# A change to a kernel

A Trainium2 kernel in Tile for eight cores. Each change is traced through the code before it is run; then its result is given, and at the end why.

## The inputs

From the reference program:

~~~python
D_MODEL = 2048
BATCH = 1
SEQ = 256
DEPTH = 1
CHUNK = 64
EPS = 1e-6
SSM_D_INNER = 2048
SSM_HEAD_DIM = 64
SSM_HEADS = SSM_D_INNER // SSM_HEAD_DIM
SSM_GROUPS = 4
SSM_HEADS_PER_GROUP = SSM_HEADS // SSM_GROUPS
SSM_STATE = 128
SSM_CONV = 4
SSD_CHUNK = 64
SSM_CONV_DIM = SSM_D_INNER + 2 * SSM_GROUPS * SSM_STATE
ATTN_HEADS = 16
ATTN_HEAD_DIM = 128
ATTN_D = ATTN_HEADS * ATTN_HEAD_DIM
IDX_HEADS = 16
IDX_HEAD_DIM = 64
TOPK_MAX = 256
ATTN_SCALE = ATTN_HEAD_DIM ** -0.5
IDX_SCALE = (IDX_HEAD_DIM ** -0.5) * (IDX_HEADS ** -0.5)
N_BRANCHES = 2
IN_SPLITS = (
    SSM_D_INNER,
    SSM_CONV_DIM,
    SSM_HEADS,
    ATTN_D,
    ATTN_D,
    ATTN_D,
    ATTN_D,
    IDX_HEADS * IDX_HEAD_DIM,
    IDX_HEAD_DIM,
    IDX_HEADS,
    N_BRANCHES * D_MODEL,
)
D_IN = sum(IN_SPLITS)
BRANCH_IN = SSM_D_INNER + ATTN_D
kernel_name = "hybrid_ssd_dsa_gated_block"
_drawn_inputs = setup_float32
def setup_float32(seed: int = 0) -> dict:
    key = jax.random.key(0)
    ks = jax.random.split(key, 14)
    f32 = jnp.float32
    x = jax.random.normal(ks[0], (BATCH, SEQ, D_MODEL), f32)
    w_in = jax.random.normal(ks[1], (DEPTH, D_MODEL, D_IN), f32) * D_MODEL ** -0.5
    conv_w = jax.random.normal(ks[2], (DEPTH, SSM_CONV, SSM_CONV_DIM), f32) * SSM_CONV ** -0.5
    conv_b = jax.random.normal(ks[3], (DEPTH, SSM_CONV_DIM), f32) * 0.02
    dt0 = jnp.exp(jax.random.uniform(ks[4], (DEPTH, SSM_HEADS), f32, np.log(1e-3), np.log(1e-1)))
    dt_bias = dt0 + jnp.log(-jnp.expm1(-dt0))
    a_log = jnp.log(jax.random.uniform(ks[5], (DEPTH, SSM_HEADS), f32, 1.0, 16.0))
    d_skip = 1.0 + 0.1 * jax.random.normal(ks[6], (DEPTH, SSM_HEADS), f32)
    gn_m = 1.0 + 0.02 * jax.random.normal(ks[7], (DEPTH, SSM_D_INNER), f32)
    gate_bias = 0.02 * jax.random.normal(ks[8], (DEPTH, N_BRANCHES * D_MODEL), f32)
    w_branch = jax.random.normal(ks[9], (DEPTH, BRANCH_IN, D_MODEL), f32) * (BRANCH_IN // N_BRANCHES) ** -0.5
    w_out = jax.random.normal(ks[10], (DEPTH, D_MODEL, D_MODEL), f32) * D_MODEL ** -0.5
    norm_in = 1.0 + 0.02 * jax.random.normal(ks[11], (DEPTH, D_MODEL), f32)
    norm_final = 1.0 + 0.02 * jax.random.normal(ks[12], (D_MODEL,), f32)
    return {"x": x, "w_in": w_in, "conv_w": conv_w, "conv_b": conv_b, "dt_bias": dt_bias,
            "a_log": a_log, "d_skip": d_skip, "gn_m": gn_m, "gate_bias": gate_bias,
            "w_branch": w_branch, "w_out": w_out, "norm_in": norm_in, "norm_final": norm_final}
def setup_float32(seed=0):
    import zlib
    import numpy as np
    out = dict(_drawn_inputs(seed))
    spreads = {}
    factors = {'conv_b': 13.696,
     'gn_m': 85.09,
     'gate_bias': 8.0,
     'norm_in': 3.484,
     'norm_final': 24.634,
     'd_skip': 49.142}
    for name, (base, spread) in spreads.items():
        noise = np.random.default_rng([zlib.crc32(name.encode()), seed]).standard_normal(out[name].shape)
        drawn = base * np.exp(spread * noise) if base else spread * noise
        out[name] = __import__('jax').numpy.asarray(drawn.astype(out[name].dtype))
    for name, factor in factors.items():
        out[name] = (out[name] * factor).astype(out[name].dtype)
    return out
def setup_inputs():
    return {k: jnp.asarray(v).astype(jnp.bfloat16) for k, v in setup_float32(0).items()}
~~~

## The kernel

This version passes the check below. Parts that the changes do not touch are left out, as marked.

~~~python
from contextlib import ExitStack
import numpy as np
import ml_dtypes
from concourse import mybir, bass
from concourse.masks import make_identity
BF = mybir.dt.bfloat16
F32 = mybir.dt.float32
ALU = mybir.AluOpType
ACT = mybir.ActivationFunctionType
AX = mybir.AxisListType
GROUPS = [list(range(8))]
NEG = -1e30
ATTN_SCALE = 128 ** -0.5
SHARD = ("core_a", "core_b", "hbm")
C_Z, C_X, C_B, C_C, C_DT = 0, 2048, 4096, 4608, 5120
C_Q, C_K, C_V, C_GA = 5152, 7200, 9248, 11296
C_QI, C_KI, C_GM, C_GB = 13344, 14368, 14448, 16496
def input_shard_spec():
    return {
        "x": (None, None, SHARD),
        "norm_in": (None, SHARD),
        "w_branch": (None, None, SHARD),
        "w_out": (None, None, SHARD),
        "gn_m": (None, SHARD),
        "dt_bias": (None, SHARD),
        "a_log": (None, SHARD),
        "d_skip": (None, SHARD),
        "norm_final": (SHARD,),
    }
# ... lines 30 to 44 left out
        hh, g = divmod(i, 2)
# ... lines 46 to 53 left out
def _visible():
    rows = []
    for r in range(8):
        for t in list(range(64 + 8 * r, 72 + 8 * r)) + list(range(128 + 16 * r, 144 + 16 * r)):
            rows.append(np.where(np.arange(256) < (t // 64 + 1) * 64, 0.0, NEG))
    return np.stack(rows).astype(ml_dtypes.bfloat16)
def kernel(tc, ins, outs):
# ... lines 61 to 63 left out
    const_d = nc.inline_tensor(const_np, name="consts")
    vis_d = nc.inline_tensor(_visible(), name="vis")
    with ExitStack() as es:
        P = es.enter_context(tc.sbuf_pool(name="sb", bufs=1))
        W = es.enter_context(tc.sbuf_pool(name="wk", bufs=2))
        W8 = es.enter_context(tc.sbuf_pool(name="w8", bufs=9))
        PS = es.enter_context(tc.psum_pool(name="ps", bufs=6))
        PT = es.enter_context(tc.psum_pool(name="pt", bufs=2))
        def ps_tile(shape):
            return PS.tile([128, 512], F32, name="mm")[: shape[0], : shape[1]]
        def tpose(out_dtype):
            t = PT.tile([128, 512], F32, name="tp")[:]
            return t.bitcast(BF) if out_dtype == BF else t
        def w8():
            return W8.tile([128, 16, 256], BF, name="w8")
        qown = P.tile([128, 8, 24], BF, name="qown")
        bcA = P.tile([128, 8, 256], BF, name="bcA")
        bias0 = P.tile([128, 128], BF, name="bias0")
        bias1 = P.tile([128, 256], BF, name="bias1")
        ssall = P.tile([128, 8, 2], F32, name="ssall")
        ymA = [P.tile([128, 8, 256], BF, name=f"ymA{j}") for j in range(2)]
        yaA = P.tile([128, 8, 512], BF, name="yaA")
        mgA = [[P.tile([128, 8, 128], BF, name=f"mgA{t}{c}") for c in range(2)] for t in range(2)]
        finA = [P.tile([128, 8, 256], BF, name=f"finA{t}") for t in range(2)]
        xTs = [P.tile([128, 8, 256], BF, name=f"xT{j}") for j in range(2)]
        ssX = P.tile([128, 9, 2], F32, name="ssX")
        ssE = [P.tile([128, 17], F32, name=f"ssE{t}") for t in range(2)]
        ssA = [s[:, 0:16].rearrange("p (r o) -> p r o", o=2) for s in ssE]
        t1 = P.tile([128, 2, 2, 128], F32, name="t1")
        wrm = t1[:].rearrange("p a b c -> p (a b c)").bitcast(BF)[:, 0:512]
        nc.vector.memset(wrm, 0.0)
        ident = P.tile([128, 128], BF, name="ident")
        make_identity(nc, ident[:])
        ident = ident[:]
# ... lines 98 to 102 left out
        kA = P.tile([64, 8, 32], F32, name="kA")
        wA = P.tile([16, 8, 24], F32, name="wA")
        dA = P.tile([128, 8, 8], F32, name="dA")
        kT = P.tile([128, 2, 256], BF, name="kTi")
        for h in range(2):
            nc.vector.memset(kT[64 - 64 * h:128 - 64 * h, h, :], 0.0)
        wMl = P.tile([128, 2, 128], BF, name="wMl")
        nc.vector.memset(wMl[:, :, 112:128], 0.0)
        shared = [*xTs, ssX, kA, wA, dA, kT, qown, bcA, bias0, bias1, ssall, *ymA, yaA, *mgA[0], *mgA[1], *finA, *ssE]
        cc = es.enter_context(tc.collective(replica_groups=GROUPS, shared_outs=[s[:] for s in shared], sems=22))
        es.enter_context(tc.manual_schedule())
        def gather(k, *pairs, **pat):
            pat = pat or {"repeat": "R p f -> S p R f"}
            inc = sum(cc.remote_dma_broadcast_einops(dst, src, remote_sem=cc.sems[k], **pat) for dst, src in pairs)
            cc.wait_inc(cc.sems[k], inc, acquire=[dst for dst, _ in pairs])
        pw = PT.tile([128, 512], F32, name="tp")
        def warm_up(n):
            for _ in range(n):
                nc.tensor.matmul(pw[:], lhsT=wrm[:, 0:128], rhs=wrm, start=True, stop=True)
        xres = P.tile([128, 2, 256], BF, name="xres")
        gcol = P.tile([128, 2], BF, name="gcol")
        cst = P.tile([128, const_np.shape[1]], BF, name="cst")
        nc.vector.memset(cst[:, off["selh"][0]:], 0.0)
        nc.scalar.dma_start(out=xres[:], in_=x[0].rearrange("(t p) d -> p t d", p=128))
        with nc.allow_non_contiguous_dma(reason="per-channel scalars"):
            nc.scalar.dma_start(out=gcol[:], in_=ins["norm_in"][0].rearrange("(k p) -> p k", p=128))
        pid = nc.sync.partition_id()
        warm = P.tile([128, 1], F32, name="warm")
        nc.scalar.activation(warm[:], t1[:, 0, 0, 0:1], ACT.Tanh)
        def C(name, rows=128):
            o, n = off[name]
            return cst[:rows, o:o + n]
        wv = w_in[0].rearrange("(k p) c -> p k c", p=128)
        queue = []
        def stream(out, in_, small=False, after=None):
            d = nc.sync.dma_start(out=out, in_=in_)
            if small:
                return
            if after is None and len(queue) >= 4:
                after = queue[-4]
            if after is not None:
                tc.add_manual_dep(d.ins, after.ins.name,
                                  mybir.DependencyInfo(mybir.DependencyClass.Sync, mybir.DependencyReason.DATA), reason="loads in flight")
            queue.append(d)
        def load_k(t, src, split):
            step = 16 // split
            for s in range(split):
                stream(t[:, s * step:(s + 1) * step, :], src[:, s * step:(s + 1) * step, :])
            return t
        def load_w(o):
            return load_k(w8(), wv[:, :, bass.ds(o, 256)], 4)
        wX, wZ = w8(), w8()
        by_parity = [slice(8 * i + j, 8 * i + j + 7, 2) for j in range(2) for i in range(2)]
        def load_part(w, o, s, after=None):
            stream(w[:, by_parity[s], :], wv[:, by_parity[s], bass.ds(pid * 256 + o, 256)], after=after)
        load_part(wX, C_X, 0)
        load_part(wX, C_X, 1)
        q = nc.gpsimd
        rows1 = P.tile([120, 128], BF, name="rows1")
        rows2 = P.tile([128, 128], BF, name="rows2")
        q.memset(rows2[:], 0.0)
        warm_up(4)
        gT = P.tile([128, 2], F32, name="gT")
        nc.vector.tensor_copy(gT[:], gcol[:])
        ssx = P.tile([128, 2], F32, name="ssx")
        junk = P.tile([128, 2, 256], BF, name="junk")
        turned = [ps_tile([128, 256]).bitcast(BF)[:, 0:256] for _ in range(2)]
        mine = [P.tile([128, 256], BF, name=f"xTm{j}") for j in range(2)]
# ... lines 171 to 184 left out
        tc.add_manual_dep(odd.ins, queue[1].ins.name,
# ... lines 186 to 190 left out
        load_part(wX, C_X, 3, odd)
        stream(wMl[:, :, 0:80], wv[:, bass.ds(pid * 2, 2), C_KI:C_KI + 80], small=True)
        stream(wMl[:, :, 80:112], wv[:, bass.ds(pid * 2, 2), C_DT:C_DT + 32], small=True)
        load_part(wZ, C_Z, 2)
        load_part(wZ, C_Z, 3)
        wQ = load_w(pid * 256 + C_Q)
        wQI = load_k(P.tile([128, 16, 128], BF, name="wQI"), wv[:, :, bass.ds(pid * 128 + C_QI, 128)], 4)
        mhalf = P.tile([128, 2], F32, name="mhalf")
        q.memset(mhalf[:], -0.5)
        def rsqrt(out, total):
            nc.gpsimd.tensor_tensor(out, total, mhalf[:, :total.shape[1]], ALU.pow)
        rss = P.tile([128, 2], F32, name="rss")
        nc.vector.tensor_reduce(rss[:], ssX[:].rearrange("p r o -> p o r"), AX.X, ALU.add)
        rsqrt(rss[:], rss[:])
        hv = P.tile([128, 10], BF, name="hv")
# ... lines 206 to 211 left out
        vis = P.tile([24, 256], BF, name="vis_sb")
        q.dma_start(out=vis[:], in_=vis_d[bass.ds(pidp * 24, 24), :])
        ones = P.tile([128, 128], BF, name="ones")
        q.memset(ones[:], 1.0)
        u = P.tile([128, 3, 260], F32, name="u")
        q.memset(u[:, :, 0:4], 0.0)
        a3 = P.tile([128, 2, 128], BF, name="a3")
        wown = P.tile([128, 24], BF, name="wown")
        selw = P.tile([128, 4, 128], BF, name="selw")
        rel = P.tile([128, 4, 256], BF, name="rel")
        for pad in (a3, wown, selw, rel):
            q.memset(pad[:], 0.0)
        low = off["selh"][0]
        stream(cst[:, 0:low], const_d[:, 0:low], small=True)
        stream(cst[0:16, low:], const_d[0:16, low:], small=True)
        wK = load_w(pid * 256 + C_K)
        wBC = load_k(P.tile([128, 16, 128], BF, name="wBC"), wv[:, :, bass.ds((pid % 2) * 512 + (pid // 2) * 128 + C_B, 128)], 4)
        wVv = load_w(pid * 256 + C_V)
        wGA = load_w(pid * 256 + C_GA)
        wG = [load_w(pid * 256 + C_GM)]
        def xT(k, t0=0, t1=256):
            return xTs[k % 2][:, k // 2, t0:t1]
        def split2(cols, n):
            parts = P.tile([128, 2, 2], BF, name=f"{n}_s")
            nc.vector.tensor_copy(parts[:, 0, :], cols)
            nc.vector.tensor_tensor(parts[:, 1, :], cols, parts[:, 0, :], ALU.subtract)
            return parts
        def spread(parts):
            ps = ps_tile([128, 256])
            for t in range(2):
                for i in range(2):
                    nc.tensor.matmul(ps[:, t * 128:(t + 1) * 128], lhsT=parts[:, i, t:t + 1].to_broadcast([128, 128]), rhs=ident,
                                     start=i == 0, stop=i == 1)
            return ps
        def proj(w, c0, m, tok0=0, mid=None):
            ps = ps_tile([m, 256 - tok0])
            mid = {8: mid} if callable(mid) else mid or {}
            for k in range(16):
                if k in mid:
                    mid[k]()
                nc.tensor.matmul(ps, lhsT=w[:, k, c0:c0 + m], rhs=xT(k, tok0), start=k == 0, stop=k == 15)
            return ps
        def half2(ps, w, parity):
            for i in range(2):
                for c in range(2):
                    for k in range(8 * i + parity, 8 * i + parity + 7, 2):
                        nc.tensor.matmul(ps[c], lhsT=w[:, k, c * 128:(c + 1) * 128], rhs=xT(k), start=k == 0, stop=k == 15)
        def proj2(w, mids=()):
            ps = [ps_tile([128, 256]) for _ in range(2)]
            for kq in range(4):
                if kq in mids:
                    mids[kq]()
                for c in range(2):
                    for k in range(4 * kq, 4 * kq + 4):
                        nc.tensor.matmul(ps[c], lhsT=w[:, k, c * 128:(c + 1) * 128], rhs=xT(k), start=k == 0, stop=k == 15)
            return ps
        def normed_half(ps):
            half = W.tile([128, 256], F32, name="half")
            nc.vector.scalar_tensor_tensor(half[:], ps, 0.5, rb[:], ALU.mult, ALU.mult)
            return half
        def tanh(a):
            th = W.tile([128, 256], F32, name="th")
            nc.scalar.activation(th[:], a, ACT.Tanh)
            return th
        def silu_of(o, th, half):
            nc.vector.scalar_tensor_tensor(o[:], th[:], 1.0, half, ALU.add, ALU.mult)
        psX = [ps_tile([128, 256]) for _ in range(2)]
        psZ = [ps_tile([128, 256]) for _ in range(2)]
# ... lines 280 to 282 left out
        cw = P.tile([128, 4, 3], F32, name="cw")
        cbias = P.tile([128, 3], F32, name="cbias")
        rb = P.tile([128, 256], F32, name="rb")
        gbias = P.tile([128, 2, 2], F32, name="gbias")
        gn = P.tile([128, 2], F32, name="gn")
        hvf = P.tile([128, 10], F32, name="hvf")
        pidv = nc.vector.partition_id()
        def params():
            ps1 = tpose(BF)
            nc.tensor.transpose(ps1[:, 0:120], rows1[:], ident[0:120, 0:120])
            cwv = ps1[:, 0:96].rearrange("p (k b) -> p k b", b=24)
            nc.vector.tensor_scalar(cw[:, :, 0:2], cwv[:, :, bass.ds(pidv * 2, 2)], 0.5, None, ALU.mult)
            bcb = (pidv % 2) * 4 + pidv // 2 + 16
            nc.vector.tensor_scalar(cw[:, :, 2:3], cwv[:, :, bass.ds(bcb, 1)], 0.5, None, ALU.mult)
            nc.vector.tensor_scalar(cbias[:, 0:2], ps1[:, bass.ds(pidv * 2 + 96, 2)], 0.5, None, ALU.mult)
            nc.vector.tensor_scalar(cbias[:, 2:3], ps1[:, bass.ds(bcb + 96, 1)], 0.5, None, ALU.mult)
        rparts = split2(rss[:], "rsd")
        def rows():
            ps = spread(rparts)
            nc.vector.tensor_copy(rb[:], ps)
            ps2 = tpose(BF)
            nc.tensor.transpose(ps2[:, 0:128], rows2[:], ident)
            nc.vector.tensor_scalar(gbias[:], ps2[:, 0:32].rearrange("p (b c) -> p b c", c=16)[:, :, bass.ds(pidv * 2, 2)], 0.5, None, ALU.mult)
            nc.vector.tensor_copy(gn[:], ps2[:, 32:34])
        dtb, dcol = hvf[:, 0:4], hvf[:, 8:10]
        acc = [P.tile([128, 256], F32, name=f"acc{i}") for i in range(3)]
        cv = [P.tile([128, 256], BF, name=f"cv{i}") for i in range(3)]
        def conv_in(i, ps):
            nc.vector.tensor_tensor(u[:, i, 4:260], ps, rb[:], ALU.mult)
            nc.scalar.activation(acc[i][:], u[:, i, 4:260], ACT.Identity, scale=cw[:, 3, i:i + 1], bias=cbias[:, i:i + 1])
        def tap_x(i, k):
            prod = W.tile([128, 256], F32, name="prod")
            nc.scalar.activation(prod[:], u[:, i, 1 + k:257 + k], ACT.Copy, scale=cw[:, k, i:i + 1])
            nc.gpsimd.tensor_tensor(acc[i][:], acc[i][:], prod[:], ALU.add)
        def tap(i, k):
            nc.vector.scalar_tensor_tensor(acc[i][:], u[:, i, 1 + k:257 + k], cw[:, k, i:i + 1], acc[i][:], ALU.mult, ALU.add)
        params()
        rows()
        half2(psX, wX, 1)
        nc.vector.tensor_copy(hvf[:], hv[:])
        psM = ps_tile([128, 512])
        for j in range(2):
            nc.tensor.matmul(psM[:, 0:256], lhsT=wMl[:, j, :], rhs=mine[j][:], start=j == 0, stop=j == 1)
# ... lines 326 to 329 left out
        kpart = P.tile([64, 256], F32, name="kpart")
        wpart = P.tile([128, 8, 24], F32, name="wpart")
        dpart = P.tile([128, 8, 2, 4], F32, name="dpart")
# ... lines 333 to 343 left out
        aneg = P.tile([128, 4], F32, name="aneg")
        nc.scalar.activation(aneg[:], hvf[:, 4:8], ACT.Exp)
        conv_in(0, psX[0])
        conv_in(1, psX[1])
        ksum = P.tile([64, 32], F32, name="ksum")
        kmine = P.tile([64, 32], BF, name="kmine")
        nc.vector.tensor_reduce(ksum[:], kA[:].rearrange("p r f -> p f r"), AX.X, ALU.add)
        nc.vector.tensor_tensor(kmine[:], ksum[:], rb[0:64, bass.ds(pidv * 32, 32)], ALU.mult)
        gather(21, *[(kT[64 * h:64 * h + 64, h, :].rearrange("p (r f) -> p r f", r=8), kmine[:]) for h in range(2)])
        dsum = P.tile([128, 2, 4], F32, name="dsum")
        nc.vector.tensor_reduce(dsum[:].rearrange("p t h -> p (t h)"), dA[:].rearrange("p r f -> p f r"), AX.X, ALU.add)
        dtx = P.tile([128, 2, 4], F32, name="dtx")
        for t in range(2):
            nc.vector.scalar_tensor_tensor(dtx[:, t, :], dsum[:, t, :], rsd[:, t:t + 1], dtb, ALU.mult, ALU.add)
        dte = P.tile([128, 2, 4], F32, name="dte")
        nc.scalar.activation(dte[:], dtx[:], ACT.Abs)
        nc.scalar.activation(dte[:], dte[:], ACT.Exp, scale=-1.0)
        for k in range(3):
            tap_x(0, k)
        wsum = P.tile([16, 24], F32, name="wsum")
        nc.vector.tensor_reduce(wsum[:], wA[:].rearrange("p r f -> p f r"), AX.X, ALU.add)
        nc.vector.tensor_tensor(wown[0:16, 0:8], wsum[:, 0:8], rb[0:16, bass.ds(pidv * 8 + 64, 8)], ALU.mult)
        nc.vector.tensor_tensor(wown[0:16, 8:24], wsum[:, 8:24], rb[0:16, bass.ds(pidv * 16 + 128, 16)], ALU.mult)
        for k in range(3):
            tap(1, k)
        hz, thz = [], []
        for j in range(2):
            hz.append(normed_half(psZ[j]))
            thz.append(tanh(hz[j][:]))
        nc.scalar.activation(dte[:], dte[:], ACT.Ln, bias=1.0)
        nc.scalar.activation(warm[:], warm[:], ACT.Exp)
        thx = [tanh(acc[i][:]) for i in range(2)]
        pida = nc.scalar.partition_id()
        def qk_drain(ps, sc, name):
            o = P.tile([128, 256], BF, name=name)
            nc.vector.scalar_tensor_tensor(o[:], ps, sc, rb[:], ALU.mult, ALU.mult)
            return o
        psQ = proj2(wQ)
        zs = [P.tile([128, 256], F32, name=f"zs{j}") for j in range(2)]
        qT = [qk_drain(psQ[j], ATTN_SCALE, f"qT{j}") for j in range(2)]
        psq = proj(wQI, 0, 128, 64)
        qall = P.tile([128, 8, 24], BF, name="qall")
        nc.vector.tensor_copy(qall[:, :, 0:8], psq[:, 0:64].rearrange("p (s f) -> p s f", f=8))
        nc.vector.tensor_copy(qall[:, :, 8:24], psq[:, 64:192].rearrange("p (s f) -> p s f", f=16))
        gather(0, (qown[:], qall[:]), rearrange="R p S f -> S p R f")
        for j in range(2):
            silu_of(zs[j], thz[j], hz[j][:])
        dt = P.tile([128, 2, 4], F32, name="dt")
        dta = P.tile([128, 2, 4], F32, name="dta")
        d3 = P.tile([128, 2, 3, 4], BF, name="d3")
        nc.vector.scalar_tensor_tensor(dt[:], dtx[:], 0.0, dte[:], ALU.max, ALU.add)
        nc.vector.scalar_tensor_tensor(dta[:], dt[:], -1.0, aneg[:].unsqueeze(1).to_broadcast([128, 2, 4]), ALU.mult, ALU.mult)
        nc.vector.tensor_copy(d3[:, :, 0, :], dta[:])
        nc.vector.tensor_tensor(dta[:], dta[:], d3[:, :, 0, :], ALU.subtract)
        nc.vector.tensor_copy(d3[:, :, 1, :], dta[:])
        nc.vector.tensor_tensor(d3[:, :, 2, :], dta[:], d3[:, :, 1, :], ALU.subtract)
        for i in range(2):
            silu_of(cv[i], thx[i], acc[i][:])
        pac = tpose(F32)
        def acum():
            part = [d3[:, t].rearrange("p a h -> p (a h)") for t in range(2)]
            nc.tensor.matmul(pac[:, 0:12], lhsT=C("tri"), rhs=part[0], start=True, stop=True)
            nc.tensor.matmul(pac[:, 12:24], lhsT=C("tri"), rhs=part[1], start=True, stop=False)
            nc.tensor.matmul(pac[:, 12:24], lhsT=ones[:], rhs=part[0], start=False, stop=True)
        prel = []
        psw_ = []
        def scores():
            psw = tpose(F32)
            psw_.append(psw)
            for i in range(4):
                nc.tensor.matmul(psw[0:96, i * 24:(i + 1) * 24], lhsT=C("er")[:, i * 96:(i + 1) * 96], rhs=wown[:], start=True, stop=True)
            for hh in range(2):
                ps = ps_tile([96, 512])
                for g in range(2):
                    nc.tensor.matmul(ps[:, g * 256:(g + 1) * 256], lhsT=qown[:, 4 * g:4 * g + 4, :].rearrange("p r t -> p (r t)"),
                                     rhs=kT[:, hh, :], start=True, stop=True)
                prel.append(ps.rearrange("p (g s) -> p g s", g=2))
        psK = proj2(wK, mids={3: acum})
        av = a3[:, :, 0:12].rearrange("p t (a h) -> p t a h", h=4)
        ac = P.tile([128, 2, 4], F32, name="ac")
        nac = P.tile([128, 2, 4], F32, name="nac")
        nc.vector.tensor_reduce(ac[:], pac[:, 0:24].rearrange("p (t a h) -> p t h a", t=2, a=3), AX.X, ALU.add)
        nc.vector.tensor_copy(av[:, :, 0, :], ac[:])
        nc.vector.tensor_scalar(nac[:], ac[:], -1.0, None, ALU.mult)
        nc.vector.tensor_tensor(ac[:], ac[:], av[:, :, 0, :], ALU.subtract)
        nc.vector.tensor_copy(av[:, :, 1, :], ac[:])
        nc.vector.tensor_tensor(av[:, :, 2, :], ac[:], av[:, :, 1, :], ALU.subtract)
        psc_ = []
        def weigh_scores():
            psc = ps_tile([128, 256])
            psc_.append(psc)
            nc.vector.tensor_tensor(selw[0:96, :, 0:24], psw_[0][0:96, 0:96].rearrange("p (i t) -> p i t", t=24),
                                    C("delta", 96).unsqueeze(1).to_broadcast([96, 4, 24]), ALU.mult)
            for hh in range(2):
                nc.scalar.activation(rel[0:96, 2 * hh:2 * hh + 2, :], prel[hh], ACT.Relu)
            for i in range(4):
                nc.tensor.matmul(psc, lhsT=selw[:, i, :], rhs=rel[:, i, :], start=i == 0, stop=i == 3)
        kkT = [qk_drain(psK[j], 1.0, f"kT{j}") for j in range(2)]
        psB = proj(wBC, 0, 128, mid={0: scores, 8: weigh_scores})
        work = [W.tile([24, 256], F32, name="work")]
        nc.vector.tensor_tensor(work[0][:], psc_[0][0:24, :], vis[:], ALU.add)
        def top8(between=None):
            m8 = W.tile([24, 8], F32, name="m8")
            nc.vector.max(m8[:], work[0][:])
            if between:
                between()
            nxt = W.tile([24, 256], F32, name="work")
            nc.vector.match_replace(nxt[:], m8[:], work[0][:], -3e38)
            work[0] = nxt
        vv = P.tile([128, 2, 256], BF, name="vv")
        def v_proj(t, mid):
            ps = ps_tile([128, 256])
            for k in range(16):
                if k in mid:
                    mid[k]()
                nc.tensor.matmul(ps, lhsT=xT(k, t * 128, (t + 1) * 128), rhs=wVv[:, k, :], start=k == 0, stop=k == 15)
            return ps
        asp = P.tile([128, 256], BF, name="asp")
        cvT = P.tile([128, 512], BF, name="cvT")
        xdt = P.tile([128, 2, 4, 64], BF, name="xdt")
        def turn():
            pas = tpose(BF)
            for t in range(2):
                nc.tensor.transpose(pas[:, t * 128:(t + 1) * 128], a3[:, t], ident)
            nc.scalar.copy(asp[:], pas[:, 0:256])
            pst = tpose(BF)
            for t in range(2):
                for j in range(2):
                    nc.tensor.transpose(pst[:, t * 256 + j * 128:t * 256 + (j + 1) * 128], cv[j][:, t * 128:(t + 1) * 128], ident)
            nc.scalar.copy(cvT[:], pst[:, 0:512])
            nc.gpsimd.tensor_tensor(xdt[:], cvT[:].rearrange("p (t h e) -> p t h e", t=2, e=64),
                                    dt[:].unsqueeze(3).to_broadcast([128, 2, 4, 64]), ALU.mult)
        def decay(h):
            pd = ps_tile([128, 384])
            sel = C("selh")[:, h * 128:(h + 1) * 128]
            nc.tensor.matmul(pd[:, 0:256], lhsT=sel, rhs=asp[:], start=True, stop=False)
            nc.tensor.matmul(pd[:, 0:128], lhsT=ident, rhs=C("negm"), start=False, stop=True)
            nc.tensor.matmul(pd[:, 256:384], lhsT=sel, rhs=asp[:, 128:256], start=True, stop=False)
            nc.tensor.matmul(pd[:, 256:384], lhsT=ident, rhs=C("negm"), start=False, stop=True)
            dec = P.tile([128, 384], F32, name=f"dec{h}")
            nc.scalar.activation(dec[:, 0:256], pd[:, 0:256], ACT.Exp, bias=nac[:, 0, h:h + 1])
            nc.scalar.activation(dec[:, 256:384], pd[:, 256:384], ACT.Exp, bias=nac[:, 1, h:h + 1])
            return dec
        dec4 = []
        def next_decay():
            dec4.append(decay(len(dec4)))
        top8()
        conv_in(2, psB)
        psV = [v_proj(0, {2: turn, 12: next_decay})]
        top8()
        for k in range(3):
            tap(2, k)
        thb = tanh(acc[2][:])
        top8()
        silu_of(cv[2], thb, acc[2][:])
        gather(1, (bcA[:], cv[2][:]))
        nc.scalar.activation(vv[:, 0, :], psV[0], ACT.Identity, scale=rsd[:, 0:1])
        psV.append(v_proj(1, {0: next_decay, 6: next_decay, 12: next_decay}))
        nc.scalar.activation(vv[:, 1, :], psV[1], ACT.Identity, scale=rsd[:, 1:2])
        BC = P.tile([128, 2, 256], BF, name="BC")
        cbs = P.tile([128, 384], F32, name="cbs")
        def cb():
            nc.scalar.copy(BC[:], bcA[:, bass.ds((pida // 2) * 2, 2), :])
            pcb = ps_tile([128, 384])
            nc.tensor.matmul(pcb[:, 0:256], lhsT=BC[:, 0, 0:128], rhs=BC[:, 1, :], start=True, stop=True)
            nc.tensor.matmul(pcb[:, 256:384], lhsT=BC[:, 0, 128:256], rhs=BC[:, 1, 128:256], start=True, stop=True)
            nc.scalar.copy(cbs[:], pcb)
        MT = []
        def weigh(dec, eng):
            m = P.tile([128, 384], BF, name=f"MT{len(MT)}")
            eng.tensor_tensor(m[:], dec[:], cbs[:], ALU.mult)
            MT.append(m)
        for _ in range(2):
            top8()
        psGA = proj(wGA, 0, 128, mid={10: cb})
        for h in range(4):
            weigh(dec4[h], nc.vector if h % 2 else nc.gpsimd)
        for _ in range(3):
            top8()
        mb = P.tile([24, 256], BF, name="mb")
        nc.vector.tensor_scalar(mb[:], work[0][:], -2e38, NEG, ALU.is_gt, ALU.mult)
        gather(2, (bias0[64:128, :], mb[0:8, 0:128]), (bias1[:], mb[8:24, :]), repeat="R p f -> S (R p) f")
        yz, sq = [], []
        def ssd_out(j):
            py = ps_tile([128, 256])
            for hh in range(2):
                h = 2 * j + hh
                o = py[hh * 64:(hh + 1) * 64, :]
                nc.tensor.matmul(o, lhsT=xdt[:, 0, h, :], rhs=MT[h][:, 0:256], start=True, stop=False)
                nc.tensor.matmul(o[:, 128:256], lhsT=xdt[:, 1, h, :], rhs=MT[h][:, 256:384], start=False, stop=True)
            y = P.tile([128, 256], F32, name=f"yz{j}")
            nc.vector.scalar_tensor_tensor(y[:], cv[j][:], dcol[:, j:j + 1], py, ALU.mult, ALU.add)
            nc.vector.tensor_tensor(y[:], y[:], zs[j][:], ALU.mult)
            yz.append(y)
            s = P.tile([128, 256], BF, name=f"sq{j}")
            nc.scalar.activation(s[:], y[:], ACT.Square)
            sq.append(s)
        sg = [P.tile([128, 256], F32, name=f"sg{h}") for h in range(2)]
        hg = normed_half(psGA)
        thg = tanh(hg[:])
        psGA = proj(wGA, 128, 128, mid={8: lambda: ssd_out(0), 14: lambda: ssd_out(1)})
        silu_of(sg[0], thg, hg[:])
        hg = normed_half(psGA)
        thg = tanh(hg[:])
        ya = P.tile([128, 512], BF, name="ya")
        ya_last = [None]
        def logits(h):
# ... lines 551 to 555 left out
            for t in range(2):
                n = 128 * (t + 1)
                nl = W.tile([128, 256], F32, name=f"nl{t}")
                nm = W.tile([128, 1], F32, name=f"nm{t}")
                nc.vector.tensor_tensor_reduce(nl[:, 0:n], pl[t], (bias0 if t == 0 else bias1)[:], -1.0, 3e38, ALU.add, ALU.min, nm[:])
                p.append(nl)
                sm.append(W.tile([128, 1], F32, name=f"sm{t}"))
                nc.scalar.activation(p[t][:, 0:n], nl[:, 0:n], ACT.Exp, bias=nm[:], scale=-1.0, accum_out=sm[t][:])
            return p, sm
        def softmax(p, sm):
            pn = []
            for t in range(2):
                n = 128 * (t + 1)
                rs = W.tile([128, 1], F32, name=f"rs{t}")
                nc.vector.reciprocal(rs[:], sm[t][:])
                pn.append(W.tile([128, 256], BF, name=f"pn{t}"))
                nc.vector.tensor_scalar(pn[t][:, 0:n], p[t][:, 0:n], rs[:], None, ALU.mult)
            return pn
        def transposed(pn):
            ptp = tpose(BF)
            for t in range(2):
                for s in range(t + 1):
                    c0 = 256 if s else t * 128
                    nc.tensor.transpose(ptp[:, c0:c0 + 128], pn[t][:, s * 128:(s + 1) * 128], ident)
            pT = W.tile([128, 384], BF, name="pT")
            nc.vector.tensor_copy(pT[:], ptp[:, 0:384])
            return pT
        def values(h, pT):
            po = ps_tile([128, 256])
            nc.tensor.matmul(po, lhsT=vv[:, 0, h * 128:(h + 1) * 128], rhs=pT[:, 0:256], start=True, stop=False)
            nc.tensor.matmul(po[:, 128:256], lhsT=vv[:, 1, h * 128:(h + 1) * 128], rhs=pT[:, 256:384], start=False, stop=True)
            ya_last[0] = nc.vector.tensor_tensor(ya[:, h * 256:(h + 1) * 256], po, sg[h][:], ALU.mult)
        tg = [P.tile([128, 2, 2, 128], F32, name=f"tg{b}") for b in range(2)]
        def gate_drain(b, c, ps):
            half = normed_half(ps)
            nc.scalar.activation(tg[b][:, :, c, :], half[:].rearrange("p (t n) -> p t n", t=2), ACT.Tanh, bias=gbias[:, b, c:c + 1])
        ssc = P.tile([128, 2], F32, name="ssc")
        def sums():
            pss = tpose(F32)
            for t in range(2):
                for j in range(2):
                    nc.tensor.matmul(pss[:, t:t + 1], lhsT=sq[j][:, t * 128:(t + 1) * 128], rhs=C("r512"), start=j == 0, stop=j == 1)
            nc.vector.tensor_copy(ssc[:], pss[:, 0:2])
            gather(3, (ssall[:], ssc[:]))
# ... lines 600 to 603 left out
        gss = P.tile([128, 2], F32, name="gss")
# ... lines 605 to 613 left out
        ym = P.tile([128, 512], BF, name="ym")
        def norm_m():
            pg = spread(gparts)
            for j in range(2):
                nc.vector.scalar_tensor_tensor(ym[:, j * 256:(j + 1) * 256], yz[j][:], gn[:, j:j + 1], pg, ALU.mult, ALU.mult)
                gather((4, 17)[j], (ymA[j][:], ym[:, j * 256:(j + 1) * 256]))
# ... lines 620 to 630 left out
        nf_bc = P.tile([128, 256], BF, name="nf_bc")
        stream(nf_bc[:], ins["norm_final"][:].partition_broadcast(128))
        tc.add_manual_dep(queue[first].ins, ya_last[0].ins.name,
# ... lines 634 to 642 left out
        for t in range(2):
            for c in range(2):
# ... lines 645 to 648 left out
                t2 = W.tile([128, 128], F32, name="t2")
                nc.vector.scalar_tensor_tensor(t2[:], tg[1][:, t, c], 1.0, pc, ALU.add, ALU.mult)
                mg = P.tile([128, 128], BF, name=f"mg{t}{c}")
                nc.vector.tensor_tensor(mg[:], t1[:, t, c], t2[:], ALU.add)
                gather(6 + 2 * t + c, (mgA[t][c][:], mg[:]))
        def final_scale(t):
            tot = W.tile([128, 1], F32, name="tot")
            nc.vector.tensor_reduce(tot[:], ssE[t][:], AX.X, ALU.add)
            rf = W.tile([128, 1], F32, name="rf")
            rsqrt(rf[:], tot[:])
            return rf
        for t in range(2):
            po = [ps_tile([128, 128]) for _ in range(2)]
            def first(h):
                for r in range(8):
                    nc.tensor.matmul(po[h], lhsT=mgA[t][0][:, r, :], rhs=wo[:, 2 * r, h * 128:(h + 1) * 128], start=r == 0, stop=False)
            first(0)
            v = W.tile([128, 256], F32, name="half")
            sq2 = W.tile([128, 256], F32, name="th")
            ssf = P.tile([128, 2], F32, name=f"ssf{t}")
            for h in range(2):
# ... lines 670 to 676 left out
                fin = P.tile([128, 128], BF, name=f"fin{t}{h}")
# ... lines 678 to 686 left out
        def scaled(t, i, eng):
            rs = slice(2 * i, 2 * i + 2)
            if eng is nc.scalar:
                eng.activation(ob[t][:, rs, :], finA[t][:, rs, :], ACT.Copy, scale=rf[t][:])
            else:
                eng.tensor_scalar(ob[t][:, rs, :], finA[t][:, rs, :], rf[t][:], None, ALU.mult)
        def store(t, i, n=1, eng=nc.sync):
            eng.dma_start(out=outs[0][0, t * 128:(t + 1) * 128, i * 512:(i + n) * 512],
                          in_=ob[t][:, 2 * i:2 * (i + n), :].rearrange("p r c -> p (r c)"))
# ... lines 696 to 706 left out
~~~

## The check

Each version is built for the chip and then run in the instruction-level simulator with its race detector on. The run must end, and the outputs must be finite and agree with the reference within bounds. A version can fail by a data race, a semaphore race, a deadlock, NaN or inf, wrong values, a read of memory that it has not written, or a refusal by the build. The simulator fills memory that was never written with NaN and refuses most reads of bytes that still belong to an earlier tile. Tile gives a tile its slot at its first write; tiles of one tag take their slots in the order in which the code first writes them, while other ready work may be reordered; a deadlock over slots is found when the kernel is built.

## Change 1, to the kernel above

~~~diff
--- before.py
+++ after.py
@@ -66,7 +66,7 @@
     with ExitStack() as es:
         P = es.enter_context(tc.sbuf_pool(name="sb", bufs=1))
         W = es.enter_context(tc.sbuf_pool(name="wk", bufs=2))
-        W8 = es.enter_context(tc.sbuf_pool(name="w8", bufs=9))
+        W8 = es.enter_context(tc.sbuf_pool(name="w8", bufs=8))
         PS = es.enter_context(tc.psum_pool(name="ps", bufs=6))
         PT = es.enter_context(tc.psum_pool(name="pt", bufs=2))
         def ps_tile(shape):
@@ -76,6 +76,7 @@
             return t.bitcast(BF) if out_dtype == BF else t
         def w8():
             return W8.tile([128, 16, 256], BF, name="w8")
+        qA = P.tile([128, 8, 48], F32, name="qA")
         qown = P.tile([128, 8, 24], BF, name="qown")
         bcA = P.tile([128, 8, 256], BF, name="bcA")
         bias0 = P.tile([128, 128], BF, name="bias0")
@@ -108,7 +109,7 @@
             nc.vector.memset(kT[64 - 64 * h:128 - 64 * h, h, :], 0.0)
         wMl = P.tile([128, 2, 128], BF, name="wMl")
         nc.vector.memset(wMl[:, :, 112:128], 0.0)
-        shared = [*xTs, ssX, kA, wA, dA, kT, qown, bcA, bias0, bias1, ssall, *ymA, yaA, *mgA[0], *mgA[1], *finA, *ssE]
+        shared = [*xTs, ssX, kA, wA, dA, kT, qA, bcA, bias0, bias1, ssall, *ymA, yaA, *mgA[0], *mgA[1], *finA, *ssE]
         cc = es.enter_context(tc.collective(replica_groups=GROUPS, shared_outs=[s[:] for s in shared], sems=22))
         es.enter_context(tc.manual_schedule())
         def gather(k, *pairs, **pat):
@@ -127,6 +128,7 @@
         with nc.allow_non_contiguous_dma(reason="per-channel scalars"):
             nc.scalar.dma_start(out=gcol[:], in_=ins["norm_in"][0].rearrange("(k p) -> p k", p=128))
         pid = nc.sync.partition_id()
+        pidt = nc.tensor.partition_id()
         warm = P.tile([128, 1], F32, name="warm")
         nc.scalar.activation(warm[:], t1[:, 0, 0, 0:1], ACT.Tanh)
         def C(name, rows=128):
@@ -194,7 +196,9 @@
         load_part(wZ, C_Z, 2)
         load_part(wZ, C_Z, 3)
         wQ = load_w(pid * 256 + C_Q)
-        wQI = load_k(P.tile([128, 16, 128], BF, name="wQI"), wv[:, :, bass.ds(pid * 128 + C_QI, 128)], 4)
+        wQI = P.tile([128, 8, 256], BF, name="wQI")
+        for h in range(2):
+            stream(wQI[:, 4 * h:4 * h + 4, :], wv[:, bass.ds((pid % 2) * 8 + 4 * h, 4), bass.ds((pid // 2) * 256 + C_QI, 256)])
         mhalf = P.tile([128, 2], F32, name="mhalf")
         q.memset(mhalf[:], -0.5)
         def rsqrt(out, total):
@@ -224,8 +228,8 @@
         low = off["selh"][0]
         stream(cst[:, 0:low], const_d[:, 0:low], small=True)
         stream(cst[0:16, low:], const_d[0:16, low:], small=True)
+        wBC = load_k(P.tile([128, 16, 128], BF, name="wBC"), wv[:, :, bass.ds((pid % 2) * 512 + (pid // 2) * 128 + C_B, 128)], 4)
         wK = load_w(pid * 256 + C_K)
-        wBC = load_k(P.tile([128, 16, 128], BF, name="wBC"), wv[:, :, bass.ds((pid % 2) * 512 + (pid // 2) * 128 + C_B, 128)], 4)
         wVv = load_w(pid * 256 + C_V)
         wGA = load_w(pid * 256 + C_GA)
         wG = [load_w(pid * 256 + C_GM)]
@@ -251,8 +255,10 @@
                     mid[k]()
                 nc.tensor.matmul(ps, lhsT=w[:, k, c0:c0 + m], rhs=xT(k, tok0), start=k == 0, stop=k == 15)
             return ps
-        def half2(ps, w, parity):
+        def half2(ps, w, parity, mid=None):
             for i in range(2):
+                if i and mid:
+                    mid()
                 for c in range(2):
                     for k in range(8 * i + parity, 8 * i + parity + 7, 2):
                         nc.tensor.matmul(ps[c], lhsT=w[:, k, c * 128:(c + 1) * 128], rhs=xT(k), start=k == 0, stop=k == 15)
@@ -269,8 +275,8 @@
             half = W.tile([128, 256], F32, name="half")
             nc.vector.scalar_tensor_tensor(half[:], ps, 0.5, rb[:], ALU.mult, ALU.mult)
             return half
-        def tanh(a):
-            th = W.tile([128, 256], F32, name="th")
+        def tanh(a, name="th"):
+            th = W.tile([128, 256], F32, name=name)
             nc.scalar.activation(th[:], a, ACT.Tanh)
             return th
         def silu_of(o, th, half):
@@ -300,6 +306,7 @@
         def rows():
             ps = spread(rparts)
             nc.vector.tensor_copy(rb[:], ps)
+        def rows_gate():
             ps2 = tpose(BF)
             nc.tensor.transpose(ps2[:, 0:128], rows2[:], ident)
             nc.vector.tensor_scalar(gbias[:], ps2[:, 0:32].rearrange("p (b c) -> p b c", c=16)[:, :, bass.ds(pidv * 2, 2)], 0.5, None, ALU.mult)
@@ -316,9 +323,8 @@
             nc.gpsimd.tensor_tensor(acc[i][:], acc[i][:], prod[:], ALU.add)
         def tap(i, k):
             nc.vector.scalar_tensor_tensor(acc[i][:], u[:, i, 1 + k:257 + k], cw[:, k, i:i + 1], acc[i][:], ALU.mult, ALU.add)
-        params()
-        rows()
-        half2(psX, wX, 1)
+        half2(psX, wX, 1, lambda: (params(), rows()))
+        rows_gate()
         nc.vector.tensor_copy(hvf[:], hv[:])
         psM = ps_tile([128, 512])
         for j in range(2):
@@ -345,6 +351,10 @@
         nc.scalar.activation(aneg[:], hvf[:, 4:8], ACT.Exp)
         conv_in(0, psX[0])
         conv_in(1, psX[1])
+        for k in range(3):
+            tap_x(0, k)
+        for k in range(3):
+            tap(1, k)
         ksum = P.tile([64, 32], F32, name="ksum")
         kmine = P.tile([64, 32], BF, name="kmine")
         nc.vector.tensor_reduce(ksum[:], kA[:].rearrange("p r f -> p f r"), AX.X, ALU.add)
@@ -358,21 +368,17 @@
         dte = P.tile([128, 2, 4], F32, name="dte")
         nc.scalar.activation(dte[:], dtx[:], ACT.Abs)
         nc.scalar.activation(dte[:], dte[:], ACT.Exp, scale=-1.0)
-        for k in range(3):
-            tap_x(0, k)
+        hz, thz = [], []
+        for j in range(2):
+            hz.append(normed_half(psZ[j]))
+            thz.append(tanh(hz[j][:]))
+        thx = [tanh(acc[i][:], "thx") for i in range(2)]
+        nc.scalar.activation(dte[:], dte[:], ACT.Ln, bias=1.0)
+        nc.scalar.activation(warm[:], warm[:], ACT.Exp)
         wsum = P.tile([16, 24], F32, name="wsum")
         nc.vector.tensor_reduce(wsum[:], wA[:].rearrange("p r f -> p f r"), AX.X, ALU.add)
         nc.vector.tensor_tensor(wown[0:16, 0:8], wsum[:, 0:8], rb[0:16, bass.ds(pidv * 8 + 64, 8)], ALU.mult)
         nc.vector.tensor_tensor(wown[0:16, 8:24], wsum[:, 8:24], rb[0:16, bass.ds(pidv * 16 + 128, 16)], ALU.mult)
-        for k in range(3):
-            tap(1, k)
-        hz, thz = [], []
-        for j in range(2):
-            hz.append(normed_half(psZ[j]))
-            thz.append(tanh(hz[j][:]))
-        nc.scalar.activation(dte[:], dte[:], ACT.Ln, bias=1.0)
-        nc.scalar.activation(warm[:], warm[:], ACT.Exp)
-        thx = [tanh(acc[i][:]) for i in range(2)]
         pida = nc.scalar.partition_id()
         def qk_drain(ps, sc, name):
             o = P.tile([128, 256], BF, name=name)
@@ -380,14 +386,21 @@
             return o
         psQ = proj2(wQ)
         zs = [P.tile([128, 256], F32, name=f"zs{j}") for j in range(2)]
+        for i in range(2):
+            silu_of(cv[i], thx[i], acc[i][:])
         qT = [qk_drain(psQ[j], ATTN_SCALE, f"qT{j}") for j in range(2)]
-        psq = proj(wQI, 0, 128, 64)
-        qall = P.tile([128, 8, 24], BF, name="qall")
-        nc.vector.tensor_copy(qall[:, :, 0:8], psq[:, 0:64].rearrange("p (s f) -> p s f", f=8))
-        nc.vector.tensor_copy(qall[:, :, 8:24], psq[:, 64:192].rearrange("p (s f) -> p s f", f=16))
-        gather(0, (qown[:], qall[:]), rearrange="R p S f -> S p R f")
-        for j in range(2):
-            silu_of(zs[j], thz[j], hz[j][:])
+        psq = [ps_tile([128, 192]) for _ in range(2)]
+        for k4 in range(2):
+            for c in range(2):
+                for k in range(4 * k4, 4 * k4 + 4):
+                    nc.tensor.matmul(psq[c], lhsT=wQI[:, k, c * 128:(c + 1) * 128],
+                                     rhs=xTs[k % 2][:, bass.ds((pidt % 2) * 4 + k // 2, 1), 64:256].rearrange("p o t -> p (o t)"),
+                                     start=k == 0, stop=k == 7)
+        qall = P.tile([128, 8, 2, 24], F32, name="qall")
+        for c, copy in enumerate((nc.scalar.copy, nc.vector.tensor_copy)):
+            copy(qall[:, :, c, 0:8], psq[c][:, 0:64].rearrange("p (s f) -> p s f", f=8))
+            copy(qall[:, :, c, 8:24], psq[c][:, 64:192].rearrange("p (s f) -> p s f", f=16))
+        gather(0, (qA[:], qall[:].rearrange("p s c f -> p s (c f)")), rearrange="R p S f -> S p R f")
         dt = P.tile([128, 2, 4], F32, name="dt")
         dta = P.tile([128, 2, 4], F32, name="dta")
         d3 = P.tile([128, 2, 3, 4], BF, name="d3")
@@ -397,19 +410,35 @@
         nc.vector.tensor_tensor(dta[:], dta[:], d3[:, :, 0, :], ALU.subtract)
         nc.vector.tensor_copy(d3[:, :, 1, :], dta[:])
         nc.vector.tensor_tensor(d3[:, :, 2, :], dta[:], d3[:, :, 1, :], ALU.subtract)
-        for i in range(2):
-            silu_of(cv[i], thx[i], acc[i][:])
         pac = tpose(F32)
         def acum():
             part = [d3[:, t].rearrange("p a h -> p (a h)") for t in range(2)]
             nc.tensor.matmul(pac[:, 0:12], lhsT=C("tri"), rhs=part[0], start=True, stop=True)
             nc.tensor.matmul(pac[:, 12:24], lhsT=C("tri"), rhs=part[1], start=True, stop=False)
             nc.tensor.matmul(pac[:, 12:24], lhsT=ones[:], rhs=part[0], start=False, stop=True)
+        psB = proj(wBC, 0, 128, mid={12: acum})
+        av = a3[:, :, 0:12].rearrange("p t (a h) -> p t a h", h=4)
+        ac = P.tile([128, 2, 4], F32, name="ac")
+        nac = P.tile([128, 2, 4], F32, name="nac")
+        nc.vector.tensor_reduce(ac[:], pac[:, 0:24].rearrange("p (t a h) -> p t h a", t=2, a=3), AX.X, ALU.add)
+        nc.vector.tensor_copy(av[:, :, 0, :], ac[:])
+        nc.vector.tensor_scalar(nac[:], ac[:], -1.0, None, ALU.mult)
+        nc.vector.tensor_tensor(ac[:], ac[:], av[:, :, 0, :], ALU.subtract)
+        conv_in(2, psB)
+        nc.vector.tensor_copy(av[:, :, 1, :], ac[:])
+        nc.vector.tensor_tensor(av[:, :, 2, :], ac[:], av[:, :, 1, :], ALU.subtract)
+        silu_of(zs[0], thz[0], hz[0][:])
+        for k in range(3):
+            tap(2, k)
+        thb = tanh(acc[2][:])
+        qv = qA[:].rearrange("p (a two) (c f) -> p a two c f", two=2, c=2)
+        nc.vector.tensor_tensor(qown[:].rearrange("p (a c) f -> p a c f", c=2), qv[:, :, 0], qv[:, :, 1], ALU.add)
+        silu_of(cv[2], thb, acc[2][:])
+        gather(1, (bcA[:], cv[2][:]))
+        silu_of(zs[1], thz[1], hz[1][:])
         prel = []
-        psw_ = []
+        psw = tpose(F32)
         def scores():
-            psw = tpose(F32)
-            psw_.append(psw)
             for i in range(4):
                 nc.tensor.matmul(psw[0:96, i * 24:(i + 1) * 24], lhsT=C("er")[:, i * 96:(i + 1) * 96], rhs=wown[:], start=True, stop=True)
             for hh in range(2):
@@ -418,30 +447,42 @@
                     nc.tensor.matmul(ps[:, g * 256:(g + 1) * 256], lhsT=qown[:, 4 * g:4 * g + 4, :].rearrange("p r t -> p (r t)"),
                                      rhs=kT[:, hh, :], start=True, stop=True)
                 prel.append(ps.rearrange("p (g s) -> p g s", g=2))
-        psK = proj2(wK, mids={3: acum})
-        av = a3[:, :, 0:12].rearrange("p t (a h) -> p t a h", h=4)
-        ac = P.tile([128, 2, 4], F32, name="ac")
-        nac = P.tile([128, 2, 4], F32, name="nac")
-        nc.vector.tensor_reduce(ac[:], pac[:, 0:24].rearrange("p (t a h) -> p t h a", t=2, a=3), AX.X, ALU.add)
-        nc.vector.tensor_copy(av[:, :, 0, :], ac[:])
-        nc.vector.tensor_scalar(nac[:], ac[:], -1.0, None, ALU.mult)
-        nc.vector.tensor_tensor(ac[:], ac[:], av[:, :, 0, :], ALU.subtract)
-        nc.vector.tensor_copy(av[:, :, 1, :], ac[:])
-        nc.vector.tensor_tensor(av[:, :, 2, :], ac[:], av[:, :, 1, :], ALU.subtract)
-        psc_ = []
+        asp = P.tile([128, 256], BF, name="asp")
+        cvT = P.tile([128, 512], BF, name="cvT")
+        xdt = P.tile([128, 2, 4, 64], BF, name="xdt")
+        def turn_a():
+            pas = tpose(BF)
+            for t in range(2):
+                nc.tensor.transpose(pas[:, t * 128:(t + 1) * 128], a3[:, t], ident)
+            nc.scalar.copy(asp[:], pas[:, 0:256])
+        def turn_x():
+            pst = tpose(BF)
+            for t in range(2):
+                for j in range(2):
+                    nc.tensor.transpose(pst[:, t * 256 + j * 128:t * 256 + (j + 1) * 128], cv[j][:, t * 128:(t + 1) * 128], ident)
+            nc.scalar.copy(cvT[:], pst[:, 0:512])
+            nc.gpsimd.tensor_tensor(xdt[:], cvT[:].rearrange("p (t h e) -> p t h e", t=2, e=64),
+                                    dt[:].unsqueeze(3).to_broadcast([128, 2, 4, 64]), ALU.mult)
+        psK = proj2(wK, mids={2: turn_a, 3: scores})
+        nc.vector.tensor_tensor(selw[0:96, :, 0:24], psw[0:96, 0:96].rearrange("p (i t) -> p i t", t=24),
+                                C("delta", 96).unsqueeze(1).to_broadcast([96, 4, 24]), ALU.mult)
+        for hh in range(2):
+            nc.scalar.activation(rel[0:96, 2 * hh:2 * hh + 2, :], prel[hh], ACT.Relu)
+        kkT = [qk_drain(psK[j], 1.0, f"kT{j}") for j in range(2)]
+        vv = P.tile([128, 2, 256], BF, name="vv")
+        def v_proj(t, mid):
+            ps = ps_tile([128, 256])
+            for k in range(16):
+                if k in mid:
+                    mid[k]()
+                nc.tensor.matmul(ps, lhsT=xT(k, t * 128, (t + 1) * 128), rhs=wVv[:, k, :], start=k == 0, stop=k == 15)
+            return ps
+        work = [W.tile([24, 256], F32, name="work")]
         def weigh_scores():
             psc = ps_tile([128, 256])
-            psc_.append(psc)
-            nc.vector.tensor_tensor(selw[0:96, :, 0:24], psw_[0][0:96, 0:96].rearrange("p (i t) -> p i t", t=24),
-                                    C("delta", 96).unsqueeze(1).to_broadcast([96, 4, 24]), ALU.mult)
-            for hh in range(2):
-                nc.scalar.activation(rel[0:96, 2 * hh:2 * hh + 2, :], prel[hh], ACT.Relu)
             for i in range(4):
                 nc.tensor.matmul(psc, lhsT=selw[:, i, :], rhs=rel[:, i, :], start=i == 0, stop=i == 3)
-        kkT = [qk_drain(psK[j], 1.0, f"kT{j}") for j in range(2)]
-        psB = proj(wBC, 0, 128, mid={0: scores, 8: weigh_scores})
-        work = [W.tile([24, 256], F32, name="work")]
-        nc.vector.tensor_tensor(work[0][:], psc_[0][0:24, :], vis[:], ALU.add)
+            nc.vector.tensor_tensor(work[0][:], psc[0:24, :], vis[:], ALU.add)
         def top8(between=None):
             m8 = W.tile([24, 8], F32, name="m8")
             nc.vector.max(m8[:], work[0][:])
@@ -450,29 +491,6 @@
             nxt = W.tile([24, 256], F32, name="work")
             nc.vector.match_replace(nxt[:], m8[:], work[0][:], -3e38)
             work[0] = nxt
-        vv = P.tile([128, 2, 256], BF, name="vv")
-        def v_proj(t, mid):
-            ps = ps_tile([128, 256])
-            for k in range(16):
-                if k in mid:
-                    mid[k]()
-                nc.tensor.matmul(ps, lhsT=xT(k, t * 128, (t + 1) * 128), rhs=wVv[:, k, :], start=k == 0, stop=k == 15)
-            return ps
-        asp = P.tile([128, 256], BF, name="asp")
-        cvT = P.tile([128, 512], BF, name="cvT")
-        xdt = P.tile([128, 2, 4, 64], BF, name="xdt")
-        def turn():
-            pas = tpose(BF)
-            for t in range(2):
-                nc.tensor.transpose(pas[:, t * 128:(t + 1) * 128], a3[:, t], ident)
-            nc.scalar.copy(asp[:], pas[:, 0:256])
-            pst = tpose(BF)
-            for t in range(2):
-                for j in range(2):
-                    nc.tensor.transpose(pst[:, t * 256 + j * 128:t * 256 + (j + 1) * 128], cv[j][:, t * 128:(t + 1) * 128], ident)
-            nc.scalar.copy(cvT[:], pst[:, 0:512])
-            nc.gpsimd.tensor_tensor(xdt[:], cvT[:].rearrange("p (t h e) -> p t h e", t=2, e=64),
-                                    dt[:].unsqueeze(3).to_broadcast([128, 2, 4, 64]), ALU.mult)
         def decay(h):
             pd = ps_tile([128, 384])
             sel = C("selh")[:, h * 128:(h + 1) * 128]
@@ -487,16 +505,9 @@
         dec4 = []
         def next_decay():
             dec4.append(decay(len(dec4)))
-        top8()
-        conv_in(2, psB)
-        psV = [v_proj(0, {2: turn, 12: next_decay})]
-        top8()
-        for k in range(3):
-            tap(2, k)
-        thb = tanh(acc[2][:])
-        top8()
-        silu_of(cv[2], thb, acc[2][:])
-        gather(1, (bcA[:], cv[2][:]))
+        psV = [v_proj(0, {2: weigh_scores, 6: next_decay, 11: turn_x})]
+        for _ in range(2):
+            top8()
         nc.scalar.activation(vv[:, 0, :], psV[0], ACT.Identity, scale=rsd[:, 0:1])
         psV.append(v_proj(1, {0: next_decay, 6: next_decay, 12: next_decay}))
         nc.scalar.activation(vv[:, 1, :], psV[1], ACT.Identity, scale=rsd[:, 1:2])
@@ -513,9 +524,9 @@
             m = P.tile([128, 384], BF, name=f"MT{len(MT)}")
             eng.tensor_tensor(m[:], dec[:], cbs[:], ALU.mult)
             MT.append(m)
-        for _ in range(2):
+        psGA = proj(wGA, 0, 128, mid={4: cb})
+        for _ in range(3):
             top8()
-        psGA = proj(wGA, 0, 128, mid={10: cb})
         for h in range(4):
             weigh(dec4[h], nc.vector if h % 2 else nc.gpsimd)
         for _ in range(3):
@@ -541,7 +552,7 @@
         sg = [P.tile([128, 256], F32, name=f"sg{h}") for h in range(2)]
         hg = normed_half(psGA)
         thg = tanh(hg[:])
-        psGA = proj(wGA, 128, 128, mid={8: lambda: ssd_out(0), 14: lambda: ssd_out(1)})
+        psGA = proj(wGA, 128, 128, mid={4: lambda: ssd_out(0), 10: lambda: ssd_out(1)})
         silu_of(sg[0], thg, hg[:])
         hg = normed_half(psGA)
         thg = tanh(hg[:])
~~~

### Trace

1. Hunks in diff order.
   - `W8` goes from 9 slots to 8. `qA` [128,8,48] F32 is new.
   - `shared` lists `qA` instead of `qown`. `pidt` is a new TensorE id.
   - `wQI` becomes [128,8,256], loaded by 2 streams instead of 4. `wBC` loads before `wK`.
   - `half2` gets a `mid`, and `tanh` a tag name. `rows` splits off `rows_gate`. `params` and `rows` move into the middle of `half2(psX, wX, 1)`.
   - The taps for `acc[0]` and `acc[1]` move ahead of `ksum`. `thz` and `thx` move ahead of Ln, with `thx` on its own tag.
   - The index query becomes a half-K product with two `psq` tiles, an F32 `qall`, and gather 0 into `qA`.
   - `psB`, its convolution and gather 1 move ahead of `psK`. `qown` becomes a local sum.
   - `turn` splits into `turn_a` and `turn_x`. `scores` and `weigh_scores` move. The `top8` calls regroup. `cb` and `ssd_out` fire earlier.

2. Space. `W8` gives back 16·256·2 = 8192 bytes per partition. `qA` adds 8·48·4 = 1536. The `thx` tag adds 2·1024 = 2048. `qall` goes from 384 to 1536, adding 1152. `wQI` stays at 4096. The net is −3456 bytes, so SBUF shrinks.

3. Can the eighth `w8` slot cause a cycle? The printed loads are wX, wZ, wQ, wK, wVv, wGA and wG[0], seven tiles. Later tiles are allocated in lines left out. A ninth would wait for `wX`, whose last printed reader is `half2(psX, wX, 1)`; a tenth would wait for `wZ`, and an eleventh for `wQ`, last read in `proj2(wQ)`. These readers depend on no later `w8` load, so the printed lines show no cycle.

4. Index query slices, by hand. For pid 5, pid%2 = 1 and pid//2 = 2.
   - h=0 loads k tiles 8..11 into slots 0..3, and h=1 loads 12..15 into 4..7. The columns are C_QI+512..767. The largest k is 8+4+4 = 16, and the largest column end is 13344+768+256 = 14368 = C_KI. Both are in bounds.
   - Matmul k=0 pairs with `xTs[0]` index 4, which is global k 8. k=3 pairs with `xTs[1]` index 5, global 11. k=7 pairs with `xTs[1]` index 7, global 15. The weight tile matches in each case.
   - k=0 has start and k=7 has stop. The two `psq` tiles are separate banks, so neither start clears the other's bits.
   - The moving operand is bf16, [128,1,192] flattened to 192 columns. The unit axis merges. It reads SBUF at a register offset with partitions still from dim 0.

5. Gather 0. `qall` is [p, s, c, f], filled for f 0:8 and 8:24 and for c=0 by ScalarE and c=1 by VectorE: 8·2·24 = 384 elements, all written, in disjoint regions and from different banks. The source view is [128,8,48] and so is `qA`. Under `R p S f -> S p R f`, core S holds core R's piece at index R. No leftover local writer of `qA` exists, and `acquire` covers the destination.

6. Does `qown` get the right pieces? `qv[:, :, 0]` is R=2a and `qv[:, :, 1]` is R=2a+1. Both carry column block a, with opposite K halves. Their sum goes to `qown` index 2a+c, which is columns (2a+c)·128, exactly what core 2a+c sent before. For a=3, c=1, the index is 7 and the columns are 896..1023. All 8·24 columns are written before `scores`. Both inputs are SBUF at partition 0, with three free dims at most, and F32 sums round to bf16 once.

7. `half2` with `mid`. At i=1, `params()` takes a `tp` bank and `rows()` takes an `mm` bank while `psX[0]` and `psX[1]` are open. Live `mm` tiles are psX×2, psZ×2 and the spread, five; `psM` is the sixth. The groups sit in different banks, so the Trainium skill's PSUM rule that a first matmul clears bits over its own bank does no harm. `rb` is still written before `conv_in`. `gbias` and `gn` come from `rows_gate`, ahead of their uses. Lines 326 to 343 are partly left out; they come after both calls, as before.

8. Do moved taps lose an input? `acc[0]` and `acc[1]` are written in `conv_in` just above. `tap_x(0, k)` makes three `prod` tiles over two slots; the third waits for the first GpSimd add, which depends on nothing later. These adds come before gather 21, so even a wait of that gather on the GpSimd queue could not hold back `thx[0]`.

9. Tag `th`. `thz[0]` and `thz[1]` fill both slots, and `thb` is the third. Its ScalarE write needs `thz[0]` released. `silu_of(zs[0], thz[0], hz[0][:])` stands before `thb` on VectorE and does not need `thb`. `thz[1]` is read by `silu_of(zs[1], ...)` after gather 1, ahead of `thg`. Tag `half` behaves alike: both are freed before `hg`. With `thx` left on `th` there would have been a conflict, but the new name separates it.

10. Tag `tp`, two slots. First writes run `pac` (psB, k=12), `pas` (psK, kq=2), `psw` (kq=3), `pst` (v_proj 0, k=11). `psw` is created before `pas` but written after it, and the slot comes at first write. `psw` takes the slot of `pac`, whose reader `tensor_reduce` comes before the `scores` inputs on VectorE. `pst` takes the slot of `pas`, freed by `nc.scalar.copy(asp...)`. No circle forms.

11. Tag `mm`. psQ×2 plus psq×2 need the spread, psM and psX/psZ banks, whose drains are all earlier. Then psB is drained by `conv_in(2, psB)`. psK×2 and two `prel` tiles make four. In `v_proj(0)`, psV, psc and the first pd join; psK is freed by `kkT` and `prel` by the Relu, both issued ahead of it. PE never waits on an instruction that follows its own.

12. VectorE queue from `d3`. `d3` feeds `acum`; `ac` then waits for PE k=12; `conv_in(2)` waits for `psB`; the `qown` add waits for gather 0, sent after `qall`. Every core sends gather 0 before needing anything from gather 1, so cores cannot block one another. `av` is complete before `turn_a` reads `a3`.

13. Late regrouping. `top8` runs 2+3+3 = 8 times, against 3+2+3 = 8 before. `work[0]` is first written in `weigh_scores`, at k=2 of the first `v_proj`, and first read after it. Decays run 1+3 = 4. `cb` at k=4 reads `bcA` after gather 1. `ssd_out(0)` at k=4 reads `MT[0]`, `MT[1]` and `xdt`, all issued earlier, and `zs` is written by then.

14. Weighing. The riskiest new access is the register-offset read of `xTs` paired with half-K weights and summed across core pairs; `(pidt % 2) * 4 + k // 2` against `(pid % 2) * 8 + 4 * h`, then `qv[:, :, 0]` plus `qv[:, :, 1]`, closes it. The residual risk is the lines left out, chiefly those allocating `w8` tiles. The version is expected to pass.

Verdict before the run: it passes the check (chance of passing: 86 in 100).

### Result

The version passed the check.

## Why change 1 passed

A near version deadlocked:

~~~text
concourse.bass_interp.DeadlockException: Deadlock detected!
Tile th_455 (needed by I-456, InstActivation from kernel.py::280) is waiting for a slot of tag 'th' (without tag= or offset=, a tile's tag is its name) of pool 'wk' (bufs=2); all of that tag's slots are held by th_449, th_453.
If the tiles on a line above must be live at the same time, raise bufs= for their tag or give some of them another tag.
Core 0, ins I-458, InstActivation from kernel.py::280 deadlocked waiting for instruction I-456, InstActivation from kernel.py::280 to start in instruction I-458
[cut]
~~~

From that version to this one:

~~~diff
--- before.py
+++ after.py
@@ -67,5 +67,5 @@
         P = es.enter_context(tc.sbuf_pool(name="sb", bufs=1))
         W = es.enter_context(tc.sbuf_pool(name="wk", bufs=2))
-        W8 = es.enter_context(tc.sbuf_pool(name="w8", bufs=9))
+        W8 = es.enter_context(tc.sbuf_pool(name="w8", bufs=8))
         PS = es.enter_context(tc.psum_pool(name="ps", bufs=6))
         PT = es.enter_context(tc.psum_pool(name="pt", bufs=2))
@@ -276,6 +276,6 @@
             nc.vector.scalar_tensor_tensor(half[:], ps, 0.5, rb[:], ALU.mult, ALU.mult)
             return half
-        def tanh(a):
-            th = W.tile([128, 256], F32, name="th")
+        def tanh(a, name="th"):
+            th = W.tile([128, 256], F32, name=name)
             nc.scalar.activation(th[:], a, ACT.Tanh)
             return th
@@ -373,5 +373,5 @@
             hz.append(normed_half(psZ[j]))
             thz.append(tanh(hz[j][:]))
-        thx = [tanh(acc[i][:]) for i in range(2)]
+        thx = [tanh(acc[i][:], "thx") for i in range(2)]
         nc.scalar.activation(dte[:], dte[:], ACT.Ln, bias=1.0)
         nc.scalar.activation(warm[:], warm[:], ACT.Exp)
~~~

The easiest place to break was the `th` tag of pool `W`, which has `bufs=2`. `thz[0]` and `thz[1]` fill both slots, and their only readers are `silu_of(zs[0], thz[0], hz[0][:])` and `silu_of(zs[1], thz[1], hz[1][:])`. This change puts `silu_of(cv[i], thx[i], acc[i][:])` ahead of both in the VectorE order.

The near version wrote `thx` with `tanh(acc[i][:])`, so also on `th`. Its message has th_455, needed by I-456, waiting while th_449 and th_453 hold the tag; these are likely `thx[0]`, `thz[0]` and `thz[1]`. The loop follows from the code:
- the tanh for `thx[0]` needs `thz[0]` released;
- that release needs the `zs[0]` product;
- on VectorE that product stands behind the `cv[0]` product, which needs `thx[0]`.

I-458, waiting for I-456 to start, is likely the next tanh. Here `tanh(acc[i][:], "thx")` gives the pair two slots of its own. `thb`, the third `th` tile, then waits only for the `zs[0]` product, which is issued before it.

The kernel before the change could share the tag because both `silu_of(zs[j], ...)` calls came before `silu_of(cv[i], ...)`. The deciding rule, a slot held until its tile's readers are done, comes from the message and the code's issue order.

On a chip. No chip run of this version is shown, and a pass in the simulator leaves that open.

The trace in hindsight. The forecast was right. Step 9 decided it, but "there would have been a conflict" is asserted: no step traces the `cv` products now standing ahead of the `zs` products on VectorE, and step 1 omits that move.

Step 1, "`thz` and `thx` move ahead of Ln", is false for `thz`, which already preceded Ln; only `thx` crossed it.

Step 10, "comes before the `scores` inputs on VectorE", is false for `wown` and `kmine`, both written before that `tensor_reduce`; only the `qown` add follows it. No circle still forms.

The recounts hold: −3456 bytes, 384 elements, 8 `top8` calls, 4 decays. Steps 3, 7 and 11 count `w8` or `mm` tiles without seeing whether the left-out lines allocate more; the pass settles those doubts for the build and simulator.

To carry over. When, under `tc.manual_schedule()`, a change moves the reader of newer tiles ahead of the readers of older tiles of the same tag on one engine, count live tiles against `bufs` and walk the loop from waiting writer through release to queue order. A separate tag with enough slots for the newer tiles breaks that loop.
